# A change to a kernel

A Trainium2 kernel in raw Bass for eight cores. Each change is traced through the code before it is run; then its result is given, and at the end why.

## The inputs

From the reference program:

~~~python
D_MODEL = 1024
BATCH = 1
SEQ = 2048
DEPTH = 1
CHUNK = 64
EPS = 1e-6
HG_WIDTH = D_MODEL // 2
HG_DK = 128
HG_DV = 128
HG_HEADS = HG_WIDTH // HG_DK
RW_WIDTH = D_MODEL - HG_WIDTH
RW_HEAD = 64
RW_HEADS = RW_WIDTH // RW_HEAD
RW_DECAY_LORA = 64
RW_A_LORA = 64
RW_GATE_LORA = 128
RW_GN_EPS = 64e-5
HG_COLS = 4 * HG_WIDTH
RW_COLS = 3 * RW_WIDTH + RW_DECAY_LORA + RW_A_LORA + RW_GATE_LORA
IN_COLS = HG_COLS + RW_COLS
D_FF = ((8 * D_MODEL // 3 + 255) // 256) * 256
kernel_name = 'hymba_hgrn2_rwkv7_hybrid_block'
_drawn_inputs = setup_inputs
def setup_inputs(seed: int = 0) -> dict:
    key = jax.random.key(seed)
    ks = jax.random.split(key, 24)
    f32 = jnp.float32
    nrm = lambda k, shape, s: jax.random.normal(k, shape, f32) * s
    return {
        'x': jax.random.normal(ks[0], (BATCH, SEQ, D_MODEL), f32),
        'norm1_w': 1.0 + nrm(ks[1], (DEPTH, D_MODEL), 0.05),
        'w_in': nrm(ks[2], (DEPTH, D_MODEL, IN_COLS), D_MODEL ** -0.5),
        'hg_lower_bounds': nrm(ks[3], (DEPTH + 1, HG_WIDTH), 0.1),
        'hg_norm_w': 1.0 + nrm(ks[4], (DEPTH, HG_WIDTH), 0.05),
        'rw_mix': jax.random.uniform(ks[5], (DEPTH, RW_COLS), f32),
        'rw_w0': jax.random.uniform(ks[6], (DEPTH, RW_WIDTH), f32, -5.0, -0.5),
        'rw_w2': nrm(ks[7], (DEPTH, RW_DECAY_LORA, RW_WIDTH), 0.1 * RW_DECAY_LORA ** -0.5),
        'rw_a0': nrm(ks[8], (DEPTH, RW_WIDTH), 0.5),
        'rw_a2': nrm(ks[9], (DEPTH, RW_A_LORA, RW_WIDTH), 0.5 * RW_A_LORA ** -0.5),
        'rw_g2': nrm(ks[10], (DEPTH, RW_GATE_LORA, RW_WIDTH), RW_GATE_LORA ** -0.5),
        'rw_k_k': 0.85 + nrm(ks[11], (DEPTH, RW_WIDTH), 0.05),
        'rw_k_a': 1.0 + nrm(ks[12], (DEPTH, RW_WIDTH), 0.05),
        'rw_r_k': nrm(ks[13], (DEPTH, RW_HEADS, RW_HEAD), 0.1),
        'rw_ln_w': 1.0 + nrm(ks[14], (DEPTH, RW_WIDTH), 0.05),
        'rw_ln_b': nrm(ks[15], (DEPTH, RW_WIDTH), 0.02),
        'w_out': nrm(ks[16], (DEPTH, D_MODEL, D_MODEL), D_MODEL ** -0.5),
        'norm2_w': 1.0 + nrm(ks[17], (DEPTH, D_MODEL), 0.05),
        'ffn_w1': nrm(ks[18], (DEPTH, D_MODEL, D_FF), D_MODEL ** -0.5),
        'ffn_w3': nrm(ks[19], (DEPTH, D_MODEL, D_FF), D_MODEL ** -0.5),
        'ffn_w2': nrm(ks[20], (DEPTH, D_FF, D_MODEL), D_FF ** -0.5),
        'final_norm_w': 1.0 + nrm(ks[21], (D_MODEL,), 0.05),
    }
def setup_inputs(seed=0):
    import zlib
    import numpy as np
    out = dict(_drawn_inputs(seed))
    spreads = {}
    factors = {'hg_lower_bounds': 8.0,
     'hg_norm_w': 2.844,
     'rw_w2': 8.0,
     'rw_k_k': 3.921,
     'rw_k_a': 2.761,
     'rw_ln_w': 3.086,
     'rw_ln_b': 7.759,
     'norm2_w': 2.686}
    for name, (base, spread) in spreads.items():
        noise = np.random.default_rng([zlib.crc32(name.encode()), seed]).standard_normal(out[name].shape)
        drawn = base * np.exp(spread * noise) if base else spread * noise
        out[name] = __import__('jax').numpy.asarray(drawn.astype(out[name].dtype))
    for name, factor in factors.items():
        out[name] = (out[name] * factor).astype(out[name].dtype)
    return out
~~~

## The kernel

This version passes the check below. Parts that the changes do not touch are left out, as marked.

~~~python
from contextlib import ExitStack
import concourse.bass as bass
from concourse import mybir
F32 = mybir.dt.float32
F32R = mybir.dt.float32r
I32 = mybir.dt.int32
ALU = mybir.AluOpType
ACT = mybir.ActivationFunctionType
AX = mybir.AxisListType
CORES = 8
P = 128
CHUNK = 64
BLOCK = 512
# ... lines 14 to 22 left out
class Stages:
    def __init__(self, sem, names, ahead=0):
        self.sem, self.names, self.ahead, self.next = sem, names.split(), ahead, 0
    def at(self, step, name):
        return (step + self.ahead) * len(self.names) + self.names.index(name) + 1
    def one(self, name):
        assert self.names[self.next] == name, (self.names[self.next], name)
        self.next = (self.next + 1) % len(self.names)
        return 1
# ... lines 32 to 44 left out
def preparation(nc, ctx, dims, consts, A):
    W, COL = dims["W"], dims["COL"]
    U = W // P
# ... lines 48 to 108 left out
def make_masks(pool, consts, tri, made_by):
    lm, eye, mk, himask, headsel, ident = (consts[k] for k in ("lm", "eye", "mk", "himask", "headsel", "ident"))
# ... lines 111 to 148 left out
def recur(nc, dims, consts, A, S, channels, rows):
    D, T, W, OWN, COL = dims["D"], dims["T"], dims["W"], dims["OWN"], dims["COL"]
# ... lines 151 to 155 left out
    NT = T // P
    NC = T // CHUNK
# ... lines 158 to 160 left out
    H = W // 64
# ... lines 162 to 165 left out
    SLOTS = 2
# ... lines 167 to 170 left out
    lm, eye, mk, himask, headsel = (consts[k] for k in ("lm", "eye", "mk", "himask", "headsel"))
    bd = headsum
    w_in = A["w_in"]
    tiles, where = [], {}
# ... lines 175 to 219 left out
    with ExitStack() as ctx:
        def sb(name, shape, dt=F32):
            return ctx.enter_context(nc.sbuf_tensor("r_" + name, shape, dt))
        def sem(name):
            return ctx.enter_context(nc.semaphore("r_" + name))
        hT = rows.split
        raw = [rows.raw[:, i].rearrange("p (k c) -> p k c", k=KT) for i in range(SLOTS)]
        wt = [[sb(f"w_hi{i}", [P, KT, P], F32R), sb(f"w_lo{i}", [P, KT, P], F32R)] for i in range(SLOTS)]
        xt = channels
        sums, squares = sb("sums", [P, 2, BLOCK]), sb("squares", [P, 2, BLOCK])
# ... lines 230 to 234 left out
        m = {k: sb("m_" + k, [P, BLOCK + 1]) for k in "kv"}
        m_own = sb("m_own", [P, OWN + 2])
        t = {k: sb("t_" + k, [P, BLOCK]) for k in "k e1 e2 cs dm dx qq ln kk kp ak".split()}
        to = {k: sb("own_" + k, [P, OWN]) for k in "r e s".split()}
        out = {k: sb("out_" + k, [P, BLOCK]) for k in ("al", "v", "kt", "i")}
        out_own = {k: sb("out_own_" + k, [P, OWN]) for k in ("rh", "rk")}
        out_bk = sb("out_bk", [P, BC, 2, CHUNK])
        keepE, keepL = sb("keep_E", [P, 2 * U * NC]), sb("keep_L", [P, 2 * U * NC])
        own_pp, own_kp, own_qq = (xt[:, 2 * i:2 * i + 2].rearrange("p k (u t) -> p (k u) t", t=OWN) for i in range(3))
        al = [sb(f"al{i}", [P, U, P]) for i in range(2)]
# ... lines 245 to 259 stand in the diff
        ostat, orstd = st[:, 24:28], st[:, 28:32]
        def was(buf, inner):
            return buf[:, :].rearrange(f"p (a b) -> p a b", b=inner)
        rho = [was(t["k"], P), was(t["e1"], P)]
        rk_ch = was(t["e2"], P)
        hg_own = sums[:, :, :].rearrange("p k (a t) -> p (k a) t", t=P).rearrange("p (u k) t -> p u k t", k=2)
        sc_own = [out_bk[:, :, :, :].rearrange("p (c h) k t -> p c (h k) t", c=2),
                  squares[:, :, :].rearrange("p c (h t) -> p c h t", h=H)]
# ... lines 268 to 272 left out
        bank = [ctx.enter_context(nc.psum_tensor(f"r_bank{i}", [P, 512], F32)) for i in range(8)]
        b4 = [b[:, :].rearrange("p (a b) -> p a b", a=4) for b in bank]
        b8 = [b[:, :].rearrange("p (a b) -> p a b", a=8) for b in bank]
        bp = [b[:, :].rearrange("p (a b c) -> p a b c", a=4, b=2) for b in bank]
        RU, NS, HK, RY, HO = 2, 3, 4, 5, 6
# ... lines 278 to 280 left out
        half = [slice(g * U, (g + 1) * U) for g in range(2)]
        ROWS = [slice(0, 64), slice(64, 128)]
# ... lines 283 to 296 left out
        RACT = Stages(sem("rw_act"), "mk ew lw sg sq ea mv la a qq px ln inv ee dd", ahead=1)
# ... lines 298 to 303 left out
        XACT, XDVE = Stages(sem("own_rw_act"), "mr", ahead=1), Stages(sem("own_rw_dve"), "r rho rk", ahead=1)
        YACT = Stages(sem("own_hg_act"), "eq nq sq eg ng sg", ahead=1)
        YDVE = Stages(sem("own_hg_dve"), "q1 qs qt g1 gs", ahead=1)
        st_rw, st_hg = sem("stored_rw"), sem("stored_hg")
# ... lines 308 to 324 stand in the diff
        OBPOOL = Stages(sem("ob_pool"), "og", ahead=2)
        zeroed, hsc_zeroed = sem("zeroed"), sem("hsc_zeroed")
        ZEROED = 2
        F3, E3 = (k[:, :].rearrange("p (u c) -> p u c", c=NC) for k in (keepL, keepE))
# ... lines 329 to 332 left out
        def is_own(n):
            return FIRST <= n < NT
        def o(n):
            return n - FIRST
# ... lines 337 to 350 left out
        def _(sp):
# ... lines 352 to 370 left out
            def own_store(w):
# ... lines 372 to 375 left out
                elif kind == "r":
                    sp.wait_ge(XDVE.sem, XDVE.at(p, "rk"))
                    store(S["rw"], p * 6 + 1, out_own["rh"], FIRST, OT).then_inc(st_own, 16)
                    store(S["rw"], p * 6 + 5, out_own["rk"], FIRST, OT).then_inc(st_own, 16)
# ... lines 380 to 389 left out
            def project_slot(s, name):
# ... lines 391 to 403 left out
                if name == "f3":
                    sp.wait_ge(RDVE.sem, RDVE.at(s, "v"))
                    store(S["rw"], p * 6 + 4, out["v"], b * BT, BT).then_inc(st_rw, 16)
                if name == "i1":
                    sp.wait_ge(RDVE.sem, RDVE.at(s, "beta"))
                    store(S["rw"], p * 6, out["al"], b * BT, BT).then_inc(st_rw, 16)
                    sp.dma_start(S["rw"][b * BT:(b + 1) * BT, :, p * 6 + 2:p * 6 + 4, :].rearrange("t p k c -> p t (k c)"),
                                 out_bk[:, :, :, :].rearrange("p (t c) k i -> p t (c k i)", t=BT)).then_inc(st_rw, 16)
            def load_a(n):
                sp.wait_ge(st_rw, (n // BT + 1) * UNITS * 48)
                sp.wait_ge(APE.sem, APE.at(n - 1, "sc1"))
# ... lines 415 to 421 stand in the diff
                        sp.wait_ge(OAPE.sem, OAPE.at(o(n) - 1, "bonus"))
                    else:
                        project_over(sp)
                    sp.dma_start(rho[n % 2], rw[:, :, 1]).then_inc(ldO, 16)
                    sp.dma_start(rk_ch, rw[:, :, 5]).then_inc(ldO, 16)
# ... lines 427 to 430 left out
            def load_h(n):
                sp.wait_ge(st_hg, (n // BT + 1) * UNITS * 32)
                sp.wait_ge(BPE.sem, BPE.at(n - 1, "hi"))
                hg = S["hg"][n].rearrange("p (u k) t -> p u k t", k=4)
                if is_own(n):
                    if is_own(n - 1):
                        sp.wait_ge(OBPE.sem, OBPE.at(o(n) - 1, "o1"))
# ... lines 438 to 463 left out
        def _(pe):
            begin(pe, [NPE, RPE, APE, *GPE, BPE, OBPE])
# ... lines 466 to 472 stand in the diff
                    pe.wait_ge(GDVE[b].sem, GDVE[b].at(n - 1, "pfin"))
                    for u in range(U):
# ... lines 475 to 481 stand in the diff
                    last = pe.transpose(b4[0][:, u], bk_ch[:, u, 1], ident[:, :])
                last.then_inc(APE.sem, APE.one("bk1"))
            def A_bonus(n):
                pe.wait_ge(AACT.sem, AACT.at(n, "bk0"))
                for u in range(U):
                    last = mm(bank[1][:, 2 * u:2 * u + 2], rk_ch[:, u], headsel[:, :])
                last.then_inc(OAPE.sem, OAPE.one("bonus"))
            def A_scores(n, s, c):
                if c == 0:
                    pe.wait_ge(AACT.sem, AACT.at(n, "bk0"))
                    pe.wait_ge(ADVE.sem, ADVE.at(n, "bk1"))
# ... lines 493 to 508 stand in the diff
                pe.wait_ge(APOOL.sem, APOOL.at(n, f"b{l}"))
                for g in range(2):
                    if i == 0:
                        pe.wait_ge(ADVE.sem, ADVE.at(n, "t"))
                    else:
                        pe.wait_ge(GDVE[g].sem, GDVE[g].at(n, f"T{LEVELS[i - 1]}"))
                    for u in range(U):
                        for r in ROWS:
                            last = mm(ybank[g][r, u], bl[(i + 1) % 2][r, g * U + u], ts[r, g * U + u])
                    last.then_inc(GPE[g].sem, GPE[g].one(f"y{l}"))
            def A_z(n, l):
                for g in range(2):
                    pe.wait_ge(GACTS[g].sem, GACTS[g].at(n, f"Y{l}"))
                    if l == 2:
                        pe.wait_ge(ADVE.sem, ADVE.at(n, "Pi"))
# ... lines 524 to 530 left out
                    for u in range(U):
                        for r in ROWS:
                            last = mm(zbank[g][r, u], turned[r, g * U + u], other[r, g * U + u])
                    last.then_inc(GPE[g].sem, GPE[g].one(f"z{l}"))
# ... lines 535 to 580 stand in the diff
                for u in range(U):
                    last = mm(b4[HO][:, u], hg_ch[:, u, 0], hg_own[:, u, 0])
                last.then_inc(OBPE.sem, OBPE.one("hs"))
            def H_turn(src, b, s, name):
                for u in range(U):
                    last = pe.transpose(b4[b][:, u], src[:, u], ident[:, :])
                last.then_inc(s.sem, s.one(name))
            def H_o(n):
                pe.wait_ge(OBDVE.sem, OBDVE.at(o(n), "hs"))
                pe.wait_ge(BACT.sem, BACT.at(n, "hi"))
                pe.wait_ge(OBACT.sem, OBACT.at(o(n), "hg"))
                for u in range(U):
                    last = mm(b4[HO][:, u], hsc[:, u], itok[:, u], start=(u == 0), stop=False)
                last.then_inc(OBPE.sem, OBPE.one("ho"))
            def H_u(n, c):
                rows = slice(64 * c, 64 * c + 64)
                if c == 0:
                    pe.wait_ge(BACT.sem, BACT.at(n, "hi"))
                else:
                    pe.wait_ge(BDVE.sem, BDVE.at(n, "ha0"))
                for u in range(U):
                    last = mm(b4[HK][:, u], ktok[rows, u], itok[rows, u])
                last.then_inc(BPE.sem, BPE.one(f"hu{c}"))
            def H_q(n, c):
                pe.wait_ge(BPOOL.sem, BPOOL.at(n - 1 + c, f"hm{1 - c}"))
                for u in range(U):
                    last = mm(b4[HO][64 * c:64 * c + 64, u], hg_own[:, u, 0, 64 * c:64 * c + 64], hst[:, u], start=False)
                last.then_inc(OBPE.sem, OBPE.one(f"o{c}"))
# ... lines 609 to 631 left out
            def product(b, kind, u, part, parts, first=0):
# ... lines 633 to 640 left out
                for k in range(KT * part // parts, KT * (part + 1) // parts):
                    last = three_passes(pe, prod(w)[:, first:BLOCK], (wt[w % SLOTS][0][:, k], wt[w % SLOTS][1][:, k]),
# ... lines 643 to 678 left out
            def mix_slot(n, name):
                s, t_, m_ = n % 2, (n + 1) % 2, n + 1
# ... lines 681 to 702 left out
                elif name == "turn1":
                    pe.wait_ge(ldH, 16 * (n + 1))
                    pe.wait_ge(BDVE.sem, BDVE.at(n - 1, "ha1"))
# ... lines 706 to 711 left out
                elif name == "n0":
# ... lines 713 to 715 left out
                    pe.wait_ge(BACT.sem, BACT.at(n, "hk"))
                    H_turn(hg_ch[:, :, 1], HK, BPE, "hi")
                elif name == "r1":
                    B_r(n, s, 1)
                    if full:
                        pe.wait_ge(OBDVE.sem, OBDVE.at(o(n), "hs"))
                        H_turn(hg_own[:, :, 1], HO, OBPE, "hg")
# ... lines 723 to 728 left out
                elif name == "n1":
                    B_n(n, s, 1)
                    if full:
                        B_y(n, s, 1)
# ... lines 733 to 739 stand in the diff
            pe.wait_ge(*constants)
            norm_sums(0)
            pe.wait_ge(loaded_c, 32)
# ... lines 743 to 750 left out
        def _(act):
            begin(act, [rows.HI, NHI, LACT, RACT, HACT, XACT, YACT, AACT, *GACTS, BACT, OBACT])
            act.preload_act_table_set(ONE_SET)
            ahead = [0]
            def copy(dst, src, s, name, scale=1.0):
                act.activation(dst, src, ACT.Copy, scale=scale).then_inc(s.sem, s.one(name))
# ... lines 757 to 775 left out
                act.activation(e, e, ACT.Ln, bias=column(prm, COL["one"])).then_inc(s.sem, s.one(ln))
# ... lines 777 to 795 left out
            def hi(b, j):
# ... lines 797 to 939 left out
            def mix_slot(n, name):
                s, t_, m_ = n % 2, (n + 1) % 2, n + 1
                ahead, now, full = m_ < NT, n >= 0, is_own(n)
                if ahead:
                    if name == "turn":
                        act.wait_ge(APE.sem, APE.at(m_, "v"))
                        act.wait_ge(BPE.sem, BPE.at(m_ - 2, "n1"))
# ... lines 947 to 964 stand in the diff
                    return
                if name == "r0":
                    act.wait_ge(BPE.sem, BPE.at(n, "r0"))
# ... lines 968 to 999 stand in the diff
                    act.activation(sq.rearrange("p (a b c) -> p a b c", a=4, b=2), ry[:, :, :, :], ACT.Square)\
                       .then_inc(OBACT.sem, OBACT.one("sq"))
                elif name == "z8":
                    act.wait_ge(OBDVE.sem, OBDVE.at(o(n), "vs"))
                    rsqrt(rstd, vstat, 64, column(prm, COL["gneps"]), ("rl", "re"), o(n), OBACT)
                elif name == "y16":
                    act.wait_ge(OBPE.sem, OBPE.at(o(n), "o1"))
                    act.wait_ge(OBDVE.sem, OBDVE.at(o(n), "vs"))
                    act.activation(sq, bank[HO][:, :], ACT.Square).then_inc(OBACT.sem, OBACT.one("sqo"))
                elif name == "z16":
                    act.wait_ge(OBDVE.sem, OBDVE.at(o(n), "os"))
                    act.wait_ge(OBDVE.sem, OBDVE.at(o(n) - 1, "on"))
                    rsqrt(orstd, ostat, P, column(prm, COL["eps"]), ("ol", "oe"), o(n), OBACT)
# ... lines 1013 to 1018 left out
            for n in range(-LEAD, NT):
                for name, ps in slots(n):
# ... lines 1021 to 1024 left out
                    if name == "z32" and FIRST - 1 <= n < NT - 1:
                        act.wait_ge(PROD.sem, PROD.at(NW - 1, "w"))
                        rows.split_hi(act, n - FIRST + 1, rows.raw)
        @block.vector
        def _(dve):
            begin(dve, [rows.LO, NSC, NLO, LDVE, RDVE, HDVE, XDVE, YDVE, ADVE, *GDVE, BDVE, OBDVE])
            ahead = [0]
            def tt(dst, a, b, op, s, name):
                dve.tensor_tensor(dst, a, b, op).then_inc(s.sem, s.one(name))
            def scores(n, t, c):
                dve.wait_ge(APE.sem, APE.at(n, f"sc{c}"))
# ... lines 1036 to 1048 stand in the diff
                dve.wait_ge(GDVE[g].sem, GDVE[g].at(n, f"T{l}"))
            def TP(n, l):
                for g in range(2):
                    T_(n, l, g)
                    dve.transpose(pb[:, half[g]], ts[:, half[g]]).then_inc(GDVE[g].sem, GDVE[g].one(f"P{l}"))
            def state(n, c):
# ... lines 1055 to 1064 stand in the diff
                dve.wait_ge(BPE.sem, BPE.at(n, f"hu{c}"))
                dve.wait_ge(BPOOL.sem, BPOOL.at(n - 1 + c, f"hm{1 - c}"))
                tt(hst[:, :, :], hst[:, :, :], b4[HK], ALU.add, BDVE, f"ha{c}")
            def total(dst, src, name):
                dve.tensor_reduce(dst, src, AX.X, ALU.add).then_inc(OBDVE.sem, OBDVE.one(name))
            ry8 = ry[:, :, :, :].rearrange("p a b c -> p (a b) c")
# ... lines 1071 to 1079 left out
            def unshift(dst, src, c, mm_, s, stage):
                dve.scalar_tensor_tensor(out=dst, in0=src, scalar=column(prm, COL["omm"] + c), in1=mm_,
                                         op0=ALU.mult, op1=ALU.add).then_inc(s.sem, s.one(stage))
            def one_plus(e, s, stage):
                dve.tensor_scalar(e, e, 1.0, None, ALU.add).then_inc(s.sem, s.one(stage))
# ... lines 1085 to 1098 left out
            def scale(b, j):
                dve.wait_ge(NSQ.sem, NSQ.at(b, "rstd"))
                for k in (2 * j, 2 * j + 1):
                    last = dve.scalar_tensor_tensor(out=xt[:, k], in0=xt[:, k], scalar=column(prm, COL["nw1"] + k),
                                                    in1=rstds[:, :], op0=ALU.mult, op1=ALU.mult)
                last.then_inc(NSC.sem, NSC.one(f"x{j}"))
# ... lines 1105 to 1145 left out
            def project_slot(s, name):
# ... lines 1147 to 1182 left out
                    dve.wait_ge(RACT.sem, RACT.at(s, "mk"))
# ... lines 1184 to 1226 left out
                elif name == "i2":
# ... lines 1228 to 1230 left out
                    dve.tensor_scalar(out["kt"][:, :], t["e1"][:, :], column(prm, COL["noml"] + p), column(prm, COL["oml"] + p),
                                      ALU.mult, ALU.add).then_inc(HDVE.sem, HDVE.one("kf"))
                    dve.wait_ge(HACT.sem, HACT.at(s, "lf"))
                    dve.wait_ge(RACT.sem, RACT.at(s, "ee"))
                    dve.tensor_tensor_scan(t["cs"][:, :], resets[:, :], t["dx"][:, :], 0.0, ALU.mult, ALU.add)\
# ... lines 1236 to 1244 left out
            def mix_slot(n, name):
                s, t_, m_ = n % 2, (n + 1) % 2, n + 1
                ahead, now, full = m_ < NT, n >= 0, is_own(n)
                if ahead:
                    if name == "r0" and is_own(m_):
                        if m_ == FIRST:
                            project_over(dve)
                            dve.memset(hsc, 0.0).then_inc(hsc_zeroed, 1)
# ... lines 1253 to 1259 stand in the diff
                        dve.wait_ge(APE.sem, APE.at(m_, "bk1"))
                        dve.wait_ge(BPE.sem, BPE.at(m_ - 2, "n1"))
                        dve.tensor_copy(bk[t_][:, 1], bank[0][:, :]).then_inc(ADVE.sem, ADVE.one("bk1"))
                    elif name == "sc0":
# ... lines 1264 to 1270 stand in the diff
                        dve.wait_ge(ADVE.sem, ADVE.at(m_, "Pm"))
                        tt(pst[:, :, :], pst[:, :, :], eye[:, :].unsqueeze(1).broadcast_to([P, H, 64]), ALU.add, ADVE, "Pi")
                        dve.wait_ge(ADVE.sem, ADVE.at(m_, "Pi"))
                        dve.transpose(ts[:, :, :], pst[:, :, :]).then_inc(ADVE.sem, ADVE.one("t"))
                    elif name in ("z2", "z4", "z8"):
                        TP(m_, int(name[1:]))
                    elif name == "z16":
                        for g in range(2):
                            T_(m_, 16, g)
                            dve.transpose(pst[:, half[g]], ts[:, half[g]]).then_inc(GDVE[g].sem, GDVE[g].one("pst"))
                    elif name == "z32":
                        dve.wait_ge(BPE.sem, BPE.at(m_ - 2, "u1"))
                        for g in range(2):
                            dve.wait_ge(GPE[g].sem, GPE[g].at(m_, "z32"))
                            dve.wait_ge(GDVE[g].sem, GDVE[g].at(m_, "pst"))
                            tt(pf[t_][:, half[g]], pst[:, half[g]], zbank[g], ALU.subtract, GDVE[g], "pfin")
# ... lines 1287 to 1298 left out
                if name == "sc0":
                    dve.wait_ge(hsc_zeroed, 1)
                    dve.wait_ge(OBPE.sem, OBPE.at(o(n), "hs"))
                    dve.wait_ge(OBPE.sem, OBPE.at(o(n) - 1, "ho"))
                    dve.copy_predicated(hsc, himask[:, :].unsqueeze(1).broadcast_to([P, U, P]), b4[HO])\
                       .then_inc(OBDVE.sem, OBDVE.one("hs"))
                elif name == "y4":
                    dve.wait_ge(OBACT.sem, OBACT.at(o(n), "ysb"))
# ... lines 1307 to 1356 left out
        def _(pool):
# ... lines 1358 to 1364 left out
            for z in (nst, hst):
# ... lines 1366 to 1369 left out
            def tt(dst, a, b, op, s, name):
                pool.tensor_tensor(dst, a, b, op).then_inc(s.sem, s.one(name))
            def level(n, i):
                tt(bl[i % 2][:, :, :], at[:, :, :], lm[:, i].unsqueeze(1).broadcast_to([P, H, 64]), ALU.mult, APOOL, f"b{1 << i}")
                pool.wait_ge(APOOL.sem, APOOL.at(n, f"b{1 << i}"))
            def factors(n):
# ... lines 1376 to 1379 left out
                tt(F3[:, :, 2 * n:2 * n + count], F3[:, :, 2 * n:2 * n + count], E3[:, :, 2 * n + 1:2 * n + 1 + count], ALU.mult,
                   BPOOL, "FF")
# ... lines 1382 to 1390 stand in the diff
            def front(mm_, c, own, n, before, after):
                pool.wait_ge(own.sem, own.at(n - 1, after))
# ... lines 1393 to 1397 left out
            def add_squares(b, j):
                pool.wait_ge(NSQ.sem, NSQ.at(b, f"s{j}"))
                tt(sums[:, :, :], sums[:, :, :], squares[:, :, :], ALU.add, NADD, f"a{j}")
                pool.wait_ge(NADD.sem, NADD.at(b, f"a{j}"))
                if j == PAIRS - 1:
                    tt(sums[:, 0], sums[:, 0], sums[:, 1], ALU.add, NADD, "a")
            def project_slot(s, name):
# ... lines 1405 to 1428 left out
                elif name == "f2":
# ... lines 1430 to 1435 left out
                    pool.tensor_scalar(t["kp"][:, :], t["e2"][:, :], column(prm, COL["k_a"] + p), column(prm, COL["omka"] + p),
                                       ALU.mult, ALU.add).then_inc(RPOOL.sem, RPOOL.one("t"))
# ... lines 1438 to 1448 left out
            def mix_slot(n, name):
                s, t_, m_ = n % 2, (n + 1) % 2, n + 1
                ahead, now, full = m_ < NT, n >= 0, is_own(n)
# ... lines 1452 to 1464 stand in the diff
                    elif name == "y8":
                        hm(n, 1)
                        pool.wait_ge(BPOOL.sem, BPOOL.at(n, "hm1"))
                if name == "r0" and is_own(m_):
                    pool.wait_ge(loaded_o, 48)
                    pool.wait_ge(OADVE.sem, OADVE.at(o(m_), "bv"))
                    flat = bv[t_].rearrange("p a b c -> p (a b c)")
                    tt(flat, flat, lnb[:, :], ALU.add, OAPOOL, "bv")
# ... lines 1473 to 1479 stand in the diff
                        level(m_, 2)
                    elif name in ("y2", "y4", "y8"):
# ... lines 1482 to 1484 left out
                if full:
                    if name == "z32":
                        pool.wait_ge(OBDVE.sem, OBDVE.at(o(n), "on"))
                        pool.wait_ge(OBACT.sem, OBACT.at(o(n), "hg"))
                        tt(oh[:, o(n), 0:W].rearrange("p (a b) -> p a b", a=U), oh[:, o(n), 0:W].rearrange("p (a b) -> p a b", a=U),
# ... lines 1490 to 1514 left out
        before = q - 1 if q < self.EARLY else q - 2
# ... lines 1516 to 1527 left out
def feed(nc, dims, consts, A, own, rows, out):
    D, DF, OT, COL = dims["D"], dims["F"], dims["OWN"] // P, dims["COL"]
    KT = D // P
    G = rows.G
    GROUPS = DF // G
# ... lines 1533 to 1536 left out
    OUTS = KT // GT
    ROWS = OUTS + GROUPS
    with ExitStack() as ctx:
        def sb(name, shape, dt=F32):
            return ctx.enter_context(nc.sbuf_tensor("f_" + name, shape, dt))
        def sem(name):
            return ctx.enter_context(nc.semaphore("f_" + name))
        RAW = 2
        x, hrow = sb("x", [P, OT, D]), sb("hrow", [P, OT, D])
        hT = [sb(f"hT_{k}", [P, KT, OT * P], F32R) for k in ("hi", "lo")]
# ... lines 1547 to 1549 left out
        up = [[sb(f"up_{k}{i}", [P, KT, 2, G], F32R) for k in ("hi", "lo")] for i in range(2)]
        dn = rows.place
        silu, prod = sb("silu", [P, 2, G]), sb("prod", [P, 2, G])
        mid = [sb(f"mid_{k}", [P, GT, OT * P], F32R) for k in ("hi", "lo")]
        norm_row, norm2_row = own["spare"]
        stat, stat2 = sb("stat", [P, 2 * OT]), sb("stat2", [P, 2 * OT])
        bank = [ctx.enter_context(nc.psum_tensor(f"f_bank{i}", [P, BLOCK], F32)) for i in range(8)]
# ... lines 1557 to 1668 left out
        def _(act):
# ... lines 1670 to 1695 left out
            def hi(g, i):
# ... lines 1697 to 1785 left out
def hymba(nc, A, out):
    D, T = A["x_t"].shape
    OWN = T // CORES
    W = D // 2
    U = W // P
# ... lines 1791 to 1796 left out
    NT = T // P
# ... lines 1798 to 1802 left out
    S = {
        "rw": nc.dram_tensor("s_rw", (NT, P, U * 6, P), F32).ap(),
        "hg": nc.dram_tensor("s_hg", (NT, P, U * 4, P), F32).ap(),
        "sdg": nc.dram_tensor("s_sdg", (OWN // P, P, 1, P), F32).ap(),
    }
    with ExitStack() as ctx:
        def sb(name, shape, dt=F32):
            return ctx.enter_context(nc.sbuf_tensor(name, shape, dt))
# ... lines 1811 to 1814 left out
        rows = Rows(nc, ctx, D)
# ... lines 1816 to 1820 left out
def kernel(**inputs):
# ... lines 1822 to 1826 left out
    _, T, D = x.shape
# ... lines 1828 to 1840 left out
    for c in range(CORES):
        rows = _np.zeros_like(x[0])
# ... lines 1843 to 1846 left out
~~~

## The check

Each version is built for the chip and then run in the instruction-level simulator with its race detector on. The run must end, and the outputs must be finite and agree with the reference within bounds. A version can fail by a data race, a semaphore race, a deadlock, NaN or inf, wrong values, a read of memory that it has not written, or a refusal by the build. The simulator fills memory that was never written with NaN and refuses most reads of bytes that still belong to an earlier tile.

## Change 1, to the kernel above

~~~diff
--- before.py
+++ after.py
@@ -245,15 +245,16 @@
         bk_ch, v_ch, hg_ch = sb("bk_ch", [P, U, 2, P]), sb("v_ch", [P, U, P]), sb("hg_ch", [P, U, 2, P])
         bk = [sb(f"bk{i}", [P, 2, W]) for i in range(2)]
         uv = [sb(f"uv{i}", [P, 2, U, 2, 64]) for i in range(2)]
-        sc = [sb(f"sc{i}", [P, 2, H, 64]) for i in range(2)]
+        sc = [sb(f"sc{i}", [P, 2, U, 64]) for i in range(2)]
         pf = [sb(f"pf{i}", [P, H, 64]) for i in range(2)]
         at = sb("at", [P, H, 64])
         bl = [sb(f"bl{i}", [P, H, 64]) for i in range(2)]
         pb = sb("pb", [P, H, 64])
         ts, pst, ys = sb("ts", [P, H, 64]), sb("pst", [P, H, 64]), sb("ys", [P, H, 64])
-        nst, hst, fb = sb("nst", [P, U, P]), sb("hst", [P, U, P]), sb("fb", [P, U, P])
+        nst, hst = sb("nst", [P, U, 64]), sb("hst", [P, U, P])
         ktok, itok = sb("ktok", [P, U, P]), sb("itok", [P, U, P])
         ry = sb("ry", [P, U, 2, 64])
+        rneg = ry[:, :, :, :].rearrange("p a b c -> p (a b) c")
         bon = sb("bon", [P, H])
         st = sb("stats", [P, 8 * 4])
         ystat, vstat, rstd = st[:, 0:8], st[:, 8:16], st[:, 16:24]
@@ -308,17 +309,17 @@
         st_own = sem("stored_own")
         ldA, ldH, ldO, ldQ, ldG = sem("loaded_a"), sem("loaded_hg"), sem("loaded_own_a"), sem("loaded_own_hg"), sem("loaded_gate")
         APE = Stages(sem("a_pe"), "v bk0 bk1 sc0 sc1", ahead=2)
-        AACT = Stages(sem("a_act"), "v0 v1 bk0 at00 at01 at10 at11", ahead=2)
-        ADVE = Stages(sem("a_dve"), "bk1 sc00 sc01 sc10 sc11 Pm Pi t", ahead=2)
+        AACT = Stages(sem("a_act"), "v00 v01 v10 v11 bk0 at0 at1", ahead=2)
+        ADVE = Stages(sem("a_dve"), "bk1 sc0 sc1 Pm Pi t", ahead=2)
         APOOL = Stages(sem("a_pool"), " ".join(f"b{l}" for l in LEVELS), ahead=2)
         GPE = [Stages(sem(f"g{g}_pe"), " ".join(f"y{l} z{l}" for l in LEVELS), ahead=2) for g in range(2)]
         GACTS = [Stages(sem(f"g{g}_act"), "Y2 Y4 Y8 Y16 Y32", ahead=2) for g in range(2)]
         GDVE = [Stages(sem(f"g{g}_dve"), "T2 P2 T4 P4 T8 P8 T16 pst pfin", ahead=2) for g in range(2)]
         OAPE, OADVE, OAPOOL = Stages(sem("oa_pe"), "bonus"), Stages(sem("oa_dve"), "bon bv"), Stages(sem("oa_pool"), "bv")
         BPE = Stages(sem("b_pe"), "r0 hk u0 n0 hi r1 u1 hu0 n1 hu1", ahead=2)
-        BACT = Stages(sem("b_act"), "R0 hk U0 hi R1 U1", ahead=2)
+        BACT = Stages(sem("b_act"), "R0 hk U00 U01 hi R1 U10 U11", ahead=2)
         BDVE = Stages(sem("b_dve"), "a0 m0 ha0 a1 m1 ha1", ahead=2)
-        BPOOL = Stages(sem("b_pool"), "FF F0 F1 hm0 hm1", ahead=2)
+        BPOOL = Stages(sem("b_pool"), "FF hm0 hm1", ahead=2)
         OBPE = Stages(sem("ob_pe"), "q0 hs y0 q1 hg ho o0 y1 gate o1", ahead=2)
         OBACT = Stages(sem("ob_act"), "hg ysb sq rl re sqo ol oe", ahead=2)
         OBDVE = Stages(sem("ob_dve"), "hs sm ymu vs yn os yw yb gy on", ahead=2)
@@ -415,7 +416,9 @@
                 sp.wait_ge(BPE.sem, BPE.at(n - 2, "r1"))
                 rw = S["rw"][n].rearrange("p (u k) t -> p u k t", k=6)
                 sp.dma_start(al[n % 2][:, :, :], rw[:, :, 0]).then_inc(ldA, 16)
-                sp.dma_start(bk_ch[:, :, :, :], rw[:, :, 2:4]).then_inc(ldA, 16)
+                sp.dma_start(bk_ch[ROWS[1], :, :, :], rw[ROWS[1], :, 2:4]).then_inc(ldA, 16)
+                for k in range(2):
+                    sp.dma_start(bk_ch[ROWS[0], :, :, ROWS[1 - k]], rw[ROWS[0], :, 2:4, ROWS[k]]).then_inc(ldA, 16)
                 sp.dma_start(v_ch[:, :, :], rw[:, :, 4]).then_inc(ldA, 16)
                 if is_own(n):
                     if n > FIRST:
@@ -466,7 +469,7 @@
             def mm(out, lhs, rhs, start=True, stop=True):
                 return pe.matmul(out, lhs, rhs, start=start, stop=stop, skip_group_check=True)
             def A_turn(n):
-                pe.wait_ge(ldA, 48 * (n + 1))
+                pe.wait_ge(ldA, 80 * (n + 1))
                 if is_own(n):
                     pe.wait_ge(ldO, 32 * (o(n) + 1))
                 for b, src, name in ((0, v_ch, "v"), (1, bk_ch[:, :, 0], "bk0")):
@@ -475,7 +478,7 @@
                         last = pe.transpose(b4[b][:, u], src[:, u], ident[:, :])
                     last.then_inc(APE.sem, APE.one(name))
             def A_turn1(n):
-                pe.wait_ge(AACT.sem, AACT.at(n, "v1"))
+                pe.wait_ge(AACT.sem, AACT.at(n, "v11"))
                 if is_own(n):
                     pe.wait_ge(OADVE.sem, OADVE.at(o(n), "bv"))
                 for u in range(U):
@@ -493,16 +496,17 @@
                     if is_own(n):
                         pe.wait_ge(OADVE.sem, OADVE.at(o(n), "bon"))
                 else:
-                    pe.wait_ge(ADVE.sem, ADVE.at(n, "sc01"))
-                    pe.wait_ge(AACT.sem, AACT.at(n, "at01"))
+                    pe.wait_ge(ADVE.sem, ADVE.at(n, "sc0"))
+                    pe.wait_ge(AACT.sem, AACT.at(n, "at0"))
                 t = slice(c * 64, c * 64 + 64)
                 for u in range(U):
                     for par in range(2):
                         rows = slice(64 * par, 64 * par + 64)
                         for r in ROWS:
-                            last = mm(b4[par][r, u, 0:64], bk_ch[rows, u, c, r], al[s][rows, u, t])
+                            held = b4[0 if r == rows else 1]
+                            last = mm(held[r, u, 0:64], bk_ch[rows, u, c, r], al[s][rows, u, t])
                             if is_own(n):
-                                last = mm(b4[par][r, u, 64:128], bk_ch[rows, u, c, r], rho[s][rows, u, t])
+                                last = mm(held[r, u, 64:128], bk_ch[rows, u, c, r], rho[s][rows, u, t])
                 last.then_inc(APE.sem, APE.one(f"sc{c}"))
             def A_y(n, l):
                 i = LEVELS.index(l)
@@ -535,46 +539,52 @@
             def B_r(n, s, c):
                 t = slice(c * 64, c * 64 + 64)
                 if c == 0:
-                    pe.wait_ge(AACT.sem, AACT.at(n, "v1"))
-                    pe.wait_ge(ADVE.sem, ADVE.at(n, "sc11"))
+                    pe.wait_ge(AACT.sem, AACT.at(n, "v11"))
+                    pe.wait_ge(ADVE.sem, ADVE.at(n, "sc1"))
                     if is_own(n - 1):
                         pe.wait_ge(OBDVE.sem, OBDVE.at(o(n - 1), "gy"))
                 else:
-                    pe.wait_ge(BACT.sem, BACT.at(n, "U0"))
-                for h in range(H):
-                    mm(bp[RU][t, h // 2, h % 2], sc[s][64:128, c, (h % 2) * U + h // 2], uv[s][64:128, c, h // 2, h % 2],
-                       start=(h == 0), stop=False)
+                    pe.wait_ge(BACT.sem, BACT.at(n, "U01"))
+                for u in range(U):
+                    for par in range(2):
+                        mm(b8[RU][ROWS[1 - par], u], sc[s][ROWS[par], c, u], uv[s][ROWS[par], c, u, par], start=(u == 0), stop=False)
                 pe.wait_ge(BDVE.sem, BDVE.at(n - 1 + c, f"m{1 - c}"))
                 for u in range(U):
-                    last = mm(b4[RU][t, u], al[s][:, u, t], nst[:, u], start=False)
+                    for par in range(2):
+                        last = mm(b8[RU][ROWS[1 - par], u], al[s][ROWS[par], u, t], nst[ROWS[par], u], start=False)
                 last.then_inc(BPE.sem, BPE.one(f"r{c}"))
                 if is_own(n):
                     pe.wait_ge(OBACT.sem, OBACT.at(o(n) - 1, "ysb"))
                     for u in range(U):
-                        last = mm(b4[RY][t, u], rho[s][:, u, t], nst[:, u], start=(u == 0), stop=False)
+                        for par in range(2):
+                            mm(b8[RY][ROWS[1 - par], c * U + u], sc_own[s][ROWS[par], c, U + u], uv[s][ROWS[par], c, u, par],
+                               start=(u == 0), stop=False)
+                            last = mm(b8[RY][ROWS[1 - par], c * U + u], rho[s][ROWS[par], u, t], nst[ROWS[par], u],
+                                      start=False, stop=False)
                     last.then_inc(OBPE.sem, OBPE.one(f"q{c}"))
             def B_u(n, s, c):
                 pe.wait_ge(BACT.sem, BACT.at(n, f"R{c}"))
                 for g in range(2):
                     pe.wait_ge(GDVE[g].sem, GDVE[g].at(n, "pfin"))
-                for h in range(H):
-                    last = mm(bp[RU][0:64, h // 2, h % 2], pf[s][64 * c:64 * c + 64, (h % 2) * U + h // 2],
-                              ry[64 * c:64 * c + 64, h // 2, h % 2])
+                for u in range(U):
+                    for r in ROWS:
+                        last = mm(b8[RU][r, U + u], pf[s][r, c * U + u], rneg[r, c * U + u])
                 last.then_inc(BPE.sem, BPE.one(f"u{c}"))
             def B_n(n, s, c):
-                pe.wait_ge(BACT.sem, BACT.at(n, f"U{c}"))
+                pe.wait_ge(BACT.sem, BACT.at(n, f"U{c}1"))
                 pe.wait_ge(ADVE.sem, ADVE.at(n, "bk1"))
                 pe.wait_ge(AACT.sem, AACT.at(n, "bk0"))
                 if c == 1:
                     pe.wait_ge(BDVE.sem, BDVE.at(n, "a0"))
                 for u in range(U):
-                    last = mm(b4[NS][:, u], bk[s][:, c, u * P:(u + 1) * P], uv[s][:, c, u])
+                    for par in range(2):
+                        last = mm(b8[NS][ROWS[par], u], bk[s][:, c, u * P + 64 * par:u * P + 64 * par + 64], uv[s][:, c, u, par])
                 last.then_inc(BPE.sem, BPE.one(f"n{c}"))
             def B_y(n, s, c):
-                t = slice(c * 64, c * 64 + 64)
-                for h in range(H):
-                    last = mm(bp[RY][t, h // 2, h % 2], sc_own[s][:, c, (h % 2) * U + h // 2], uv[s][:, c, h // 2, h % 2],
-                              start=False)
+                for u in range(U):
+                    for par in range(2):
+                        last = mm(b8[RY][ROWS[1 - par], c * U + u], sc_own[s][ROWS[1 - par], c, u], uv[s][ROWS[1 - par], c, u, par],
+                                  start=False)
                 last.then_inc(OBPE.sem, OBPE.one(f"y{c}"))
             def H_scores(n):
                 pe.wait_ge(OBDVE.sem, OBDVE.at(o(n) - 1, "on"))
@@ -733,7 +743,7 @@
                     H_u(n, 1)
                 elif name == "y4" and full:
                     pe.wait_ge(loaded_o, 48)
-                    pe.wait_ge(BACT.sem, BACT.at(n, "U1"))
+                    pe.wait_ge(BACT.sem, BACT.at(n, "U11"))
                     mm(bank[RU][:, :], sdg, g2[:, :]).then_inc(OBPE.sem, OBPE.one("gate"))
                 elif name == "z4" and full:
                     H_q(n, 1)
@@ -947,18 +957,17 @@
                         if is_own(m_ - 2):
                             act.wait_ge(OBPE.sem, OBPE.at(o(m_ - 2), "y1"))
                         for c in range(2):
-                            copy(uv[t_][64:128, c], bp[0][64 * c:64 * c + 64], AACT, f"v{c}")
+                            for par in range(2):
+                                copy(uv[t_][ROWS[par], c, :, par], bp[0][ROWS[c], :, par], AACT, f"v{c}{par}")
                         act.wait_ge(APE.sem, APE.at(m_, "bk0"))
                         copy(bk[t_][:, 0], bank[1][:, :], AACT, "bk0")
                     elif name == "sc0":
                         act.wait_ge(APOOL.sem, APOOL.at(m_ - 1, "b32"))
-                        for g in range(2):
-                            act.wait_ge(APE.sem, APE.at(m_, "sc0"))
-                            copy(at[0:64, half[g]], b4[g][0:64, :, 0:64], AACT, f"at0{g}")
+                        act.wait_ge(APE.sem, APE.at(m_, "sc0"))
+                        copy(at[:, half[0]], b4[1][:, :, 0:64], AACT, "at0")
                     elif name == "sc1":
-                        for g in range(2):
-                            act.wait_ge(APE.sem, APE.at(m_, "sc1"))
-                            copy(at[64:128, half[g]], b4[g][0:64, :, 0:64], AACT, f"at1{g}")
+                        act.wait_ge(APE.sem, APE.at(m_, "sc1"))
+                        copy(at[:, half[1]], b4[1][:, :, 0:64], AACT, "at1")
                     elif name[0] == "y":
                         Y(m_, int(name[1:]))
                 if not now:
@@ -968,32 +977,37 @@
                     act.wait_ge(BPE.sem, BPE.at(n - 1, "u1"))
                     if is_own(n - 1):
                         act.wait_ge(OBDVE.sem, OBDVE.at(o(n - 1), "gy"))
-                    copy(ry[0:64], bp[RU][0:64], BACT, "R0", -1.0)
+                    copy(rneg[:, half[0]], b8[RU][:, 0:U], BACT, "R0", -1.0)
                 elif name == "turn1":
                     act.wait_ge(BPE.sem, BPE.at(n, "hk"))
                     act.wait_ge(BPE.sem, BPE.at(n - 1, "hu1"))
                     copy(ktok[:, :, :], b4[HK], BACT, "hk")
                 elif name == "u0":
                     act.wait_ge(BPE.sem, BPE.at(n, "u0"))
-                    copy(uv[s][0:64, 0], bp[RU][0:64], BACT, "U0")
+                    for par in range(2):
+                        copy(uv[s][ROWS[1 - par], 0, :, par], b8[RU][ROWS[1 - par], U:2 * U], BACT, f"U0{par}")
                 elif name == "n0":
                     act.wait_ge(BPE.sem, BPE.at(n, "hi"))
                     copy(itok[:, :, :], b4[HK], BACT, "hi")
                 elif name == "r1":
                     act.wait_ge(BPE.sem, BPE.at(n, "r1"))
-                    copy(ry[64:128], bp[RU][64:128], BACT, "R1", -1.0)
+                    copy(rneg[:, half[1]], b8[RU][:, 0:U], BACT, "R1", -1.0)
                     if full:
                         act.wait_ge(OBPE.sem, OBPE.at(o(n), "hg"))
                         act.wait_ge(OBPOOL.sem, OBPOOL.at(o(n) - 1, "og"))
                         copy(gtok, b4[HO], OBACT, "hg")
                 elif name == "u1":
                     act.wait_ge(BPE.sem, BPE.at(n, "u1"))
-                    copy(uv[s][0:64, 1], bp[RU][0:64], BACT, "U1")
+                    for par in range(2):
+                        copy(uv[s][ROWS[1 - par], 1, :, par], b8[RU][ROWS[1 - par], U:2 * U], BACT, f"U1{par}")
                 if not full:
                     return
                 if name == "n1":
                     act.wait_ge(OBPE.sem, OBPE.at(o(n), "y1"))
-                    copy(ry[:, :, :, :], bp[RY], OBACT, "ysb")
+                    for par in range(2):
+                        act.activation(ry[ROWS[0], :, par], b8[RY][ROWS[1 - par], 0:U], ACT.Copy)
+                    act.activation(ry[ROWS[1], :, 0], b8[RY][ROWS[1], U:2 * U], ACT.Copy)
+                    copy(ry[ROWS[1], :, 1], b8[RY][ROWS[0], U:2 * U], OBACT, "ysb")
                 elif name == "z4":
                     act.wait_ge(OBDVE.sem, OBDVE.at(o(n), "ymu"))
                     act.wait_ge(OBDVE.sem, OBDVE.at(o(n) - 1, "os"))
@@ -1036,13 +1050,12 @@
                 dve.wait_ge(BPE.sem, BPE.at(n - 2, "r1"))
                 if is_own(n - 2):
                     dve.wait_ge(OBPE.sem, OBPE.at(o(n - 2), "y1"))
-                for g in range(2):
-                    dve.wait_ge(AACT.sem, AACT.at(n, f"at{c}{g}"))
-                    if is_own(n):
-                        dve.tensor_tensor(sc_own[t][:, c, half[g]], b4[g][:, :, 64:128],
-                                          mk[:, 1].unsqueeze(1).broadcast_to([P, U, 64]), ALU.mult)
-                    tt(sc[t][:, c, half[g]], b4[g][:, :, 0:64], mk[:, 0].unsqueeze(1).broadcast_to([P, U, 64]), ALU.mult,
-                       ADVE, f"sc{c}{g}")
+                if is_own(n):
+                    dve.wait_ge(AACT.sem, AACT.at(n, f"at{c}"))
+                    upto = mk[:, 1].unsqueeze(1).broadcast_to([P, U, 64])
+                    dve.tensor_tensor(sc_own[t][:, c, half[0]], b4[1][:, :, 64:128], upto, ALU.mult)
+                    dve.tensor_tensor(sc_own[t][:, c, half[1]], b4[0][:, :, 64:128], upto, ALU.mult)
+                tt(sc[t][:, c], b4[0][:, :, 0:64], mk[:, 0].unsqueeze(1).broadcast_to([P, U, 64]), ALU.mult, ADVE, f"sc{c}")
             def T_(n, l, g):
                 dve.wait_ge(GPE[g].sem, GPE[g].at(n, f"z{l}"))
                 tt(ts[:, half[g]], ts[:, half[g]], zbank[g], ALU.subtract, GDVE[g], f"T{l}")
@@ -1055,10 +1068,11 @@
                 dve.wait_ge(BPE.sem, BPE.at(n, f"n{c}"))
                 if is_own(n):
                     dve.wait_ge(OBPE.sem, OBPE.at(o(n), f"q{c}"))
-                tt(nst[:, :, :], nst[:, :, :], b4[NS], ALU.add, BDVE, f"a{c}")
+                tt(nst[:, :, :], nst[:, :, :], b8[NS][:, 0:U], ALU.add, BDVE, f"a{c}")
                 dve.wait_ge(BDVE.sem, BDVE.at(n, f"a{c}"))
-                dve.wait_ge(BPOOL.sem, BPOOL.at(n, f"F{c}"))
-                tt(nst[:, :, :], nst[:, :, :], fb[:, :, :], ALU.mult, BDVE, f"m{c}")
+                dve.wait_ge(BPOOL.sem, BPOOL.at(n, "FF"))
+                tt(nst[:, :, :], nst[:, :, :], F3[:, 0:U, 2 * n + c:2 * n + c + 1].broadcast_to([P, U, 64]), ALU.mult,
+                   BDVE, f"m{c}")
             def add_h(n, c):
                 if is_own(n):
                     dve.wait_ge(OBPE.sem, OBPE.at(o(n), f"o{c}"))
@@ -1253,7 +1267,7 @@
                         dve.wait_ge(OAPE.sem, OAPE.at(o(m_), "bonus"))
                         dve.tensor_copy(bon[:, :], bank[1][:, 0:H]).then_inc(OADVE.sem, OADVE.one("bon"))
                         dve.wait_ge(OADVE.sem, OADVE.at(o(m_), "bon"))
-                        dve.wait_ge(AACT.sem, AACT.at(m_, "v1"))
+                        dve.wait_ge(AACT.sem, AACT.at(m_, "v11"))
                         tt(bv[t_].rearrange("p a b c -> p (a b) c"), b8[0],
                            bon[:, :].unsqueeze(2).broadcast_to([P, H, 64]), ALU.mult, OADVE, "bv")
                     elif name == "turn1":
@@ -1264,7 +1278,7 @@
                         scores(m_, t_, 0)
                     elif name == "sc1":
                         scores(m_, t_, 1)
-                        dve.wait_ge(AACT.sem, AACT.at(m_, "at11"))
+                        dve.wait_ge(AACT.sem, AACT.at(m_, "at1"))
                         for g in range(2):
                             dve.wait_ge(GDVE[g].sem, GDVE[g].at(m_ - 1, "pfin"))
                         tt(pst[:, :, :], at[:, :, :], lm[:, 0].unsqueeze(1).broadcast_to([P, H, 64]), ALU.mult, ADVE, "Pm")
@@ -1382,9 +1396,6 @@
                 pool.wait_ge(BPOOL.sem, BPOOL.at(n, "FF"))
             def factor(n, c):
                 return F3[:, :, 2 * n + c:2 * n + c + 1]
-            def fb_(n, c):
-                tt(fb[:, :, :], bd[:, :].unsqueeze(1).broadcast_to([P, U, P]), factor(n, c)[:, 0:U].broadcast_to([P, U, P]),
-                   ALU.mult, BPOOL, f"F{c}")
             def hm(n, c):
                 pool.wait_ge(BDVE.sem, BDVE.at(n, f"ha{c}"))
                 tt(hst[:, :, :], hst[:, :, :], factor(n, c)[:, U:2 * U].broadcast_to([P, U, P]), ALU.mult, BPOOL, f"hm{c}")
@@ -1452,13 +1463,6 @@
                 if now:
                     if name == "turn":
                         factors(n)
-                        pool.wait_ge(BDVE.sem, BDVE.at(n - 1, "m1"))
-                        fb_(n, 0)
-                        pool.wait_ge(BPOOL.sem, BPOOL.at(n, "F0"))
-                    elif name == "sc1":
-                        pool.wait_ge(BDVE.sem, BDVE.at(n, "m0"))
-                        fb_(n, 1)
-                        pool.wait_ge(BPOOL.sem, BPOOL.at(n, "F1"))
                     elif name == "n1":
                         hm(n, 0)
                         pool.wait_ge(BPOOL.sem, BPOOL.at(n, "hm0"))
@@ -1473,7 +1477,7 @@
                     pool.wait_ge(OAPOOL.sem, OAPOOL.at(o(m_), "bv"))
                 if ahead:
                     if name == "r1":
-                        pool.wait_ge(AACT.sem, AACT.at(m_, "at11"))
+                        pool.wait_ge(AACT.sem, AACT.at(m_, "at1"))
                         for g in range(2):
                             pool.wait_ge(GPE[g].sem, GPE[g].at(m_ - 1, "y32"))
                         level(m_, 1)
~~~

### Trace

1. The hunks in order.
   - Buffers: `sc` shrinks to `[P, 2, U, 64]`, `nst` to `[P, U, 64]`, `fb` goes, and `rneg` is a view of `ry`.
   - Stages: AACT "v00 v01 v10 v11 bk0 at0 at1", ADVE "bk1 sc0 sc1 Pm Pi t", BACT with U00, U01, U10, U11, BPOOL "FF hm0 hm1".
   - `load_a`: `bk_ch` arrives by three DMAs.
   - `A_turn` waits for 80; `A_turn1` waits for v11.
   - `A_scores`: a new choice between banks 0 and 1.
   - `B_r`, `B_u`, `B_n`, `B_y`: per-parity 64-row matmuls in RU, NS, RY. `gate` waits for U11.
   - ACT: copies of v, at, R, U and ysb.
   - DVE: `scores`, `state`, and waits on v11 and at1.
   - Pool: `fb_` and its waits removed; level 1 waits for at1.

2. DMA counts and contents. W=512, so U=4. `load_a` issues al, bk rows 64:128, bk twice for rows 0:64, and v: five DMAs, 5·16 = 80, which is `80 * (n + 1)`. Load n+1 waits for `APE.at(n, "sc1")`, after the wait for load n, so two loads never mix their counts.
   The store "p t (c k i)" puts chunk c in slot 2+c, with key kind k in column half k. Formerly `at[0:64]` came from half 0 and `sc[64:128]` multiplied v, so half 0 is beta and half 1 is the key (kt for short in this trace). The two row-0:64 DMAs cross halves: k=0 (beta) goes to columns 64:128, k=1 (kt) to 0:64. Together with rows 64:128 they cover every byte of `bk_ch`.
   Shapes are `[64, 4, 2, 64]` on both sides, partition in dim 0. The DRAM side has four dims (u step 768, slot step 128). The Trainium skill states no refusal for that; the builder's limit is not printed, so it stays a small doubt.

3. Do the scores land consistently? In `A_scores`, par=0: r=0:64 equals rows, so bank 0 rows 0:64 hold kt; r=64:128 puts beta in bank 1 rows 64:128. Par=1: r=0:64 puts beta in bank 1 rows 0:64; r=64:128 puts kt in bank 0. Hence bank 0 is kt at ROWS[par] and bank 1 is beta at ROWS[1-par]. The Trainium skill's PSUM page reports an error when two row tiles write one bank × quadrant together; here each quadrant of a bank receives one row tile, so `held` satisfies it.

4. ACT and DVE in banks 0 and 1. ACT reads only `b4[1]` for at. DVE, when not own, reads only `b4[0]`, so dropping the wait on at leaves different banks. When own, it waits for `at{c}` before `b4[1]`. PE for c=1 waits for both sc0 and at0. After sc1, `Pm` and `level(m_, 1)` wait for at1, which guards y2 through b2 and `t`. No engine pair meets in a bank.

5. `at` is now indexed by (row half = 1-par, slot = c*U+u): `half[0]` gets chunk 0, `half[1]` chunk 1. `A_y`, `A_z` and pfin act per row half and slot, so the meaning travels to `pf[s][r, c*U+u]`. The masks `lm` and `eye` served both row halves before. `mk[:, 0]` on rows 0:64 formerly fed products no reader used, and its construction is left out; `mk[:, 1]` was used on all rows.

6. v and U. `uv[ROWS[par], c, :, par]` takes v; order v00, v01, v10, v11 agrees with Stages. U fills `uv[ROWS[1-par], c, :, par]`. Every row that `B_n` reads is written. `bk` after the transpose has kt at ROWS[par] and beta at ROWS[1-par] for that parity's channels, so the K=128 contraction in `B_n` is kt·v + beta·U, output on ROWS[par] of `b8[NS]`, slots 0..3. `state` adds `b8[NS][:, 0:U]`: shapes [128,4,64] agree.

7. `B_r`, n=0, c=0: u=0, par=0 starts at RU rows 64:128, par=1 at rows 0:64. Each start clears its own quadrants; u=1..3 overwrite cleared bits; the al·nst matmuls add. Contracted rows are par throughout. ACT negates slots 0:4 into `rneg[:, 0:4]`; `B_u` contracts r=1-par and writes slots 4:8 after R0. It changes row tile within a quadrant, but only after the R wait. c=1 waits for U01, after both reads of slots 4:8. For n+1, `B_n(n,1)` already waited for U11.

8. Does c=1's start in RY destroy chunk 0? It clears bits of the whole bank in those quadrants, chunk 0's slots 0:4 included. OBPE's order is "q0 hs y0 q1", so y0 has made its last addition; bits go, data stays. Inside c=0, u=0: start, then rho adds; u=1 begins on a clear bit; y0 adds. The sums survive.
   Row tiles: q0 uses par into ROWS[1-par]; y0 uses 1-par there. y0 follows `B_n`, whose U01 wait follows u0, issued after q0; the TensorE page has matmuls complete in order. From y0 to q1 there is the m0 wait, which needs n0 complete and two DVE operations. The exact issue place of y0 is left out, so strict completion before q1 is not printed, but eight RU matmuls also intervene and PE writes land in issue order.

9. `sc_own`: half[0] is beta·rho from bank 1, half[1] is kt·rho from bank 0. `B_r` takes `U + u` with v on ROWS[par]; `B_y` takes `u` with U on ROWS[1-par]. Both agree. Its q read is later than the ADVE sc1 wait, and reuse at n+2 waits for y1.

10. ysb. Row half 0 takes slots 0:4 from ROWS[1-par]; row half 1 takes slots 4:8, par 0 from rows 64:128, par 1 from rows 0:64. Right for chunk order and head. Four ACT operations on a strict FIFO, the last carrying the increment. They overwrite `rneg`, whose last reader u1 precedes y1 on PE. R0 of n+1 waits for gy.

11. Decay. The old `fb` was the block mask times a per-partition factor; `nst` is now only the diagonal blocks, so `F3[:, 0:U, 2n+c]` broadcast over 64 is the same factor. FF(n) precedes it by a wait, and the next `factors` starts at column 2n+2. Both SBUF inputs start at partition 0. The removed pool waits on m0 and m1 guarded `fb` alone among printed lines. BPOOL issue order FF (turn), hm0 (n1), hm1 (y8) agrees.

12. Weighing. No printed line gives a race, a stale read or a wrong sum. What remains is possible only: the four-dim DMA at build, `mk[:, 0]` on rows 0:64, and y0 against q1 row tiles. The riskiest access is the second RY start; y0 standing before q1 in OBPE closes it. The forecast is a pass.

Verdict before the run: it passes the check (chance of passing: 77 in 100).

### Result

The version failed with a data race.

~~~text
PsumBankConflict: PSUM bank conflict (core 0): PE WRITE(r_bank5) and the earlier PE WRITE(r_bank5) both use PSUM bank 5, partitions 64-95, and nothing orders them: the earlier instruction is PE instruction #6359 and engine PE is only synchronized with PE instructions through #6352. PSUM collision: two Tensor Engine matmuls from different row tiles (stationary operands at SBUF partitions 64 and 0, tiling mode 64x64) write the same PSUM bank quadrant (partitions 64-127 and 64-127) without ordering. The PE array runs different row tiles of one tiling mode concurrently; on trn2 this is NRT error 1004 (PSUM_COLLISION) at 4 or more fp32 columns per matmul and silently wrong sums at 1-2 columns.
Prior Instruction I-8387 :  PE Matmult out=[dt.float32@r_bank5_set+32960:[[512, 64], [1, 64]]] in=[dt.float32@r_uv0_set+65920:[[1024, 64], [1, 64]], dt.float32@r_out_bk_set+65728:[[1024, 64], [1, 64]]] start_tensor_calc=False stop_tensor_calc=True tile_size=(64, 64) tile_position=(64, 64) 
Current Instruction I-8447 :  PE Matmult wait:S[r_ob_act]>=10 out=[dt.float32@r_bank5_set+33024:[[512, 64], [1, 64]]] in=[dt.float32@r_uv0_set+512:[[1024, 64], [1, 64]], dt.float32@r_out_bk_set+768:[[1024, 64], [1, 64]]] start_tensor_calc=True stop_tensor_calc=False tile_size=(64, 64) tile_position=(0, 64) 
~~~

## Trying a fix

Step 8 met this pair but wrongly let issue order excuse it. The message's output offsets are 64·512+192 and 64·512+256: rows 64-127 of `b8[RY]`, slots 3 and 4. The prior is y0 at u=3, par=0, row tile 64; the current is the first q1 matmul, row tile 0. `B_y` was changed to contract ROWS[1-par] and `B_r` ROWS[par] into the same quadrants. Before q1, PE waits for m0, whose DVE chain counts n0 and q0, not y0. The number 6352 fits n0's last matmul, likely directly before y0's eight: 6359 is the seventh. Neither RU work nor queue order separates row tiles. q1 must wait for y0's completion; its first RY matmul is the narrowest place. The U01, U11 and ysb waits cover q0/y0, q1/y1 and y1/next q0.

~~~diff
--- before.py
+++ after.py
@@ -556,4 +556,6 @@
                 if is_own(n):
                     pe.wait_ge(OBACT.sem, OBACT.at(o(n) - 1, "ysb"))
+                    if c == 1:
+                        pe.wait_ge(OBPE.sem, OBPE.at(o(n), "y0"))
                     for u in range(U):
                         for par in range(2):
~~~

The y0 increment sits on the last of its eight matmuls, so the wait covers #6359 and everything before it. OBPE's order places y0 before q1 on the same engine, so the wait cannot starve, and no count or buffer changes. RU's row-tile changes already have the R and U waits, and within `A_scores` banks 0 and 1 keep one row tile per quadrant. A value error that the early stop hid, such as the mask rows, remains the main risk. Chance of passing: 85 in 100.

The patched version passed the check.

The pass confirms that waiting for y0 before q1 satisfies the detector and that the values agree; the patched version was not run on a chip. The wait cures the fault, since y0's increment sits on its last matmul. It keeps the whole change. That n0 lies directly before y0 is a guess at left-out lines, marked likely. The printed lines show no other place to mend.

## Why change 1 failed

The rule comes from the message and the PSUM page: different row tiles of one tiling mode must not write one bank × quadrant without synchronisation, even at disjoint columns. Before the change, the `B_y` and `rho` matmuls contracted all 128 rows, and y0 and q1 wrote different `t` halves of the bank.

The pages give error 1004 when such writes overlap, here at 64 columns. Whether a chip would still overlap the two across the `RU` matmuls between them was not tried.

The trace in hindsight. Step 8 reached the exact pair and closed it with "eight RU matmuls also intervene and PE writes land in issue order". The PSUM page it relied on asks software to synchronise different row tiles.

The eight `RU` matmuls of step 8 are those after the `m0` wait. `B_r` issues sixteen for c=1, and neither number is a wait on y0.

Step 12 repeats the error with "y0 standing before q1 in OBPE closes it". A place in a Stages list is issue order. Its "No printed line gives a race" is false for the same reason. It listed "y0 against q1 row tiles" as open and then forecast a pass without a wait that covers the pair.

Step 12's doubts about the four-dimension DMA and `mk[:, 0]` are cleared for the check by the patched version's pass. The `has_written` reasoning in step 8 holds once y0 has finished before q1's start, as the added wait ensures.

To carry over. When a change splits full-height matmuls into 64-row tiles, list for each PSUM bank × quadrant the successive row tiles of one tiling mode that write it, and require an explicit drain between them or a wait on the completion of the earlier tile's last matmul, or of a PE matmul issued after it (as u0 covers q0 before y0), not on that of an instruction before it.
